# MLP tail: the last two down-projection chunks of the second half merged in PSUM, residual add moved to the vector engine, last row tile finished in two column halves

A Trainium2 kernel in raw Bass, reviewed for correctness before it was run.

## The reference

~~~python
import math
import jax, jax.numpy as jnp
from jax import lax
import numpy as np
D_MODEL = 1024
BATCH = 1
SEQ = 2048
DEPTH = 1
HEAD_DIM = 64
FOX_HEADS = 8
FOX_WIDTH = FOX_HEADS * HEAD_DIM
DIFF_HEADS = 4
DIFF_V_DIM = 2 * HEAD_DIM
DIFF_WIDTH = DIFF_HEADS * DIFF_V_DIM
DIFF_QK_WIDTH = DIFF_HEADS * 2 * HEAD_DIM
MIX_WIDTH = FOX_WIDTH + DIFF_WIDTH
D_FF = 4 * D_MODEL
Q_BLOCK = 128
RMS_EPS = 1e-6
FORGET_BIAS_INIT = 3.0
LAMBDA_INIT_STD = 0.1
IN_SPLITS = (FOX_WIDTH, FOX_WIDTH, FOX_WIDTH, FOX_HEADS, DIFF_QK_WIDTH, DIFF_QK_WIDTH, DIFF_WIDTH)
IN_COLS = sum(IN_SPLITS)
kernel_name = "hybrid_fox_diffattn_block"
def rmsnorm(x, g):
    xf = x.astype(jnp.float32)
    y = xf * lax.rsqrt(jnp.mean(xf * xf, axis=-1, keepdims=True) + RMS_EPS)
    return (y * g.astype(jnp.float32)).astype(x.dtype)
def lambda_init_fn(layer_idx):
    return 0.8 - 0.6 * math.exp(-0.3 * layer_idx)
def alibi_slopes(n_heads):
    return jnp.asarray(2.0 ** (-8.0 * np.arange(1, n_heads + 1) / n_heads), dtype=jnp.float32)
def sweep_query_blocks(step, seq):
    n_blocks = seq // Q_BLOCK
    out = lax.map(step, jnp.arange(n_blocks))
    out = jnp.moveaxis(out, 0, 1)
    return out.reshape(out.shape[0], seq, out.shape[-1])
def causal_positions(i, seq):
    q_pos = i * Q_BLOCK + jnp.arange(Q_BLOCK)
    k_pos = jnp.arange(seq)
    return q_pos, k_pos, k_pos[None, :] <= q_pos[:, None]
def forgetting_attention(q, k, v, f_logit):
    B, S, H, Dh = q.shape
    scale = Dh ** -0.5
    c = jnp.cumsum(jax.nn.log_sigmoid(f_logit.astype(jnp.float32)), axis=1)
    c = jnp.transpose(c, (0, 2, 1))
    def step(i):
        start = i * Q_BLOCK
        q_i = lax.dynamic_slice_in_dim(q, start, Q_BLOCK, axis=1)
        c_i = lax.dynamic_slice_in_dim(c, start, Q_BLOCK, axis=2)
        _, _, mask = causal_positions(i, S)
        s = jnp.einsum('bqhd,bkhd->bhqk', q_i, k).astype(jnp.float32) * scale
        s = s + c_i[..., :, None] - c[..., None, :]
        s = jnp.where(mask, s, -jnp.inf)
        p = jax.nn.softmax(s, axis=-1)
        o = jnp.einsum('bhqk,bkhd->bqhd', p.astype(v.dtype), v)
        return o.reshape(B, Q_BLOCK, H * Dh)
    return sweep_query_blocks(step, S)
def differential_attention(q, k, v, lam, g_sub, lam_init):
    B, S, H, _, Dh = q.shape
    Dv = v.shape[-1]
    scale = Dh ** -0.5
    slopes = alibi_slopes(H)
    def step(i):
        start = i * Q_BLOCK
        q_i = lax.dynamic_slice_in_dim(q, start, Q_BLOCK, axis=1)
        q_pos, k_pos, mask = causal_positions(i, S)
        dist = (q_pos[:, None] - k_pos[None, :]).astype(jnp.float32)
        bias = -slopes[:, None, None] * dist
        s = jnp.einsum('bqhnd,bkhnd->bhnqk', q_i, k).astype(jnp.float32) * scale
        s = s + bias[None, :, None]
        s = jnp.where(mask, s, -jnp.inf)
        p = jax.nn.softmax(s, axis=-1)
        a = p[:, :, 0] - lam * p[:, :, 1]
        o = jnp.einsum('bhqk,bkhd->bqhd', a.astype(v.dtype), v)
        o = rmsnorm(o, g_sub) * (1.0 - lam_init)
        return o.reshape(B, Q_BLOCK, H * Dv)
    return sweep_query_blocks(step, S)
def setup_inputs(seed: int = 0) -> dict:
    key = jax.random.key(seed)
    ks = jax.random.split(key, 16)
    f32 = jnp.float32
    def gain(k, n):
        return 1.0 + 0.02 * jax.random.normal(k, (DEPTH, n), f32)
    return {
        "x": jax.random.normal(ks[0], (BATCH, SEQ, D_MODEL), f32),
        "g_pre_mix": gain(ks[1], D_MODEL),
        "w_in": jax.random.normal(ks[2], (DEPTH, D_MODEL, IN_COLS), f32) * D_MODEL ** -0.5,
        "b_forget": FORGET_BIAS_INIT + 0.1 * jax.random.normal(ks[3], (DEPTH, FOX_HEADS), f32),
        "lambda_q1": LAMBDA_INIT_STD * jax.random.normal(ks[4], (DEPTH, HEAD_DIM), f32),
        "lambda_k1": LAMBDA_INIT_STD * jax.random.normal(ks[5], (DEPTH, HEAD_DIM), f32),
        "lambda_q2": LAMBDA_INIT_STD * jax.random.normal(ks[6], (DEPTH, HEAD_DIM), f32),
        "lambda_k2": LAMBDA_INIT_STD * jax.random.normal(ks[7], (DEPTH, HEAD_DIM), f32),
        "g_subln": gain(ks[8], DIFF_V_DIM),
        "w_out": jax.random.normal(ks[9], (DEPTH, MIX_WIDTH, D_MODEL), f32) * MIX_WIDTH ** -0.5,
        "g_post_mix": gain(ks[10], D_MODEL),
        "g_pre_mlp": gain(ks[11], D_MODEL),
        "w_up": jax.random.normal(ks[12], (DEPTH, D_MODEL, D_FF), f32) * D_MODEL ** -0.5,
        "w_down": jax.random.normal(ks[13], (DEPTH, D_FF, D_MODEL), f32) * D_FF ** -0.5,
        "g_post_mlp": gain(ks[14], D_MODEL),
    }
def reference(x, g_pre_mix, w_in, b_forget, lambda_q1, lambda_k1, lambda_q2, lambda_k2,
              g_subln, w_out, g_post_mix, g_pre_mlp, w_up, w_down, g_post_mlp):
    B, S, _ = x.shape
    split_idx = [int(v) for v in np.cumsum(IN_SPLITS)[:-1]]
    for l in range(DEPTH):
        h = rmsnorm(x, g_pre_mix[l])
        proj = jnp.einsum('bsd,dc->bsc', h, w_in[l])
        fq, fk, fv, f_logit, dq, dk, dv = jnp.split(proj, split_idx, axis=-1)
        f_logit = f_logit + b_forget[l]
        fox = forgetting_attention(
            fq.reshape(B, S, FOX_HEADS, HEAD_DIM),
            fk.reshape(B, S, FOX_HEADS, HEAD_DIM),
            fv.reshape(B, S, FOX_HEADS, HEAD_DIM),
            f_logit)
        lam_init = lambda_init_fn(l)
        lam = (jnp.exp(jnp.sum(lambda_q1[l].astype(jnp.float32) * lambda_k1[l].astype(jnp.float32)))
               - jnp.exp(jnp.sum(lambda_q2[l].astype(jnp.float32) * lambda_k2[l].astype(jnp.float32)))
               + lam_init)
        diff = differential_attention(
            dq.reshape(B, S, DIFF_HEADS, 2, HEAD_DIM),
            dk.reshape(B, S, DIFF_HEADS, 2, HEAD_DIM),
            dv.reshape(B, S, DIFF_HEADS, DIFF_V_DIM),
            lam, g_subln[l], lam_init)
        mix = jnp.einsum('bsc,cd->bsd', jnp.concatenate([fox, diff], axis=-1), w_out[l])
        x = x + rmsnorm(mix, g_post_mix[l])
        h = rmsnorm(x, g_pre_mlp[l])
        u = jnp.square(jax.nn.relu(jnp.einsum('bsd,df->bsf', h, w_up[l])))
        x = x + rmsnorm(jnp.einsum('bsf,fd->bsd', u, w_down[l]), g_post_mlp[l])
    return x
_drawn_inputs = setup_inputs
def setup_inputs(seed=0):
    import zlib
    import numpy as np
    out = dict(_drawn_inputs(seed))
    spreads = {}
    factors = {'b_forget': 23.312,
     'g_subln': 3.849,
     'g_post_mix': 10.567,
     'g_pre_mlp': 37.481,
     'g_post_mlp': 60.904}
    for name, (base, spread) in spreads.items():
        noise = np.random.default_rng([zlib.crc32(name.encode()), seed]).standard_normal(out[name].shape)
        drawn = base * np.exp(spread * noise) if base else spread * noise
        out[name] = __import__('jax').numpy.asarray(drawn.astype(out[name].dtype))
    for name, factor in factors.items():
        out[name] = (out[name] * factor).astype(out[name].dtype)
    return out
~~~

## The kernel before

This version passed the check below.

Parts that the change does not touch are left out, as marked.

~~~python
from collections import defaultdict, namedtuple
from contextlib import ExitStack
import concourse.bass as bass
from concourse import mybir
F32 = mybir.dt.float32
F32R = mybir.dt.float32r
ALU = mybir.AluOpType
ACT = mybir.ActivationFunctionType
AX = mybir.AxisListType
P = 128
D = 1024
S = 2048
KT = D // P
RT = S // P
HD = 64
DFF = 4 * D
EPS = 1e-6
FOX_HEADS = 8
DIFF_HEADS = 4
LAM_INIT = 0.2
LOGIT_COL = 3 * FOX_HEADS * HD
FOX, DIFF = 0, 1
ROOT = D ** -0.5
MASKED = -float(2 ** 100)
def f32(ap):
    return ap.bitcast(F32)
class Room:
    def __init__(self, nc, ctx, stage):
        self.nc, self.ctx, self.stage = nc, ctx, stage
    def sb(self, name, shape, dt=F32):
        return self.ctx.enter_context(self.nc.sbuf_tensor(f"{self.stage}_{name}", shape, dt))
# ... lines 32 to 35 left out
    def ps(self, name, shape):
        return self.ctx.enter_context(self.nc.psum_tensor(f"{self.stage}_{name}", shape, F32))
    def sem(self, name):
        return self.ctx.enter_context(self.nc.semaphore(f"{self.stage}_{name}"))
# ... lines 40 to 169 left out
def project(nc, keep, x, g_pre_mix, w_in, b_forget, lams, g_subln, qk, vals, q_rows, k_rows):
    H, D4 = FOX_HEADS, DIFF_HEADS
    SEGS = P // H
    SEG = S // SEGS
    XR = 3
    OR = 4
    logits = nc.dram_tensor("logits", [2, H, S], F32).ap()
# ... lines 177 to 204 left out
    with ExitStack() as ctx:
# ... lines 206 to 268 left out
        ROWS = 16 * 16
        GATES = 13
# ... lines 271 to 418 left out
        def _(act):
# ... lines 420 to 437 left out
            def store(job):
# ... lines 439 to 446 left out
                else:
                    act.dma_start(vals[job.n, :, job.rb * P:(job.rb + 1) * P, :].rearrange("i p c -> p i c"),
                                  src.rearrange("p (i c) -> p i c", c=256)).then_inc(stored[job.out % OR], 16)
            for t in range(3):
                square(t)
            act.wait_ge(wl_loaded, 16)
            act.activation(wl[:, :, 0:H], wl_raw[:, :, :], ACT.Copy).then_inc(wl_ready, 1)
            waiting = None
            for what, m, lo, hi in sequence:
                if what == "flip":
                    act.wait_ge(flipped, m + 1)
                    act.activation(held(0, m * P, P), pair(m), ACT.Copy).then_inc(h_hi_ready, 1)
                    if m + 3 < RT:
                        square(m + 3)
# ... lines 461 to 466 left out
                if job.out is not None:
                    if job.what != "logit":
                        act.wait_ge(multiplied, m + 1)
                        if job.out >= OR:
                            act.wait_ge(stored[job.out % OR], 16 * (job.out // OR))
                        act.activation(out_view(job, 0), acc_view(job), ACT.Copy, scale=scale_of(job))\
                            .then_inc(out_hi, 1)
# ... lines 474 to 476 left out
                if m == carry_job - 7:
                    act.wait_ge(gate_step, 3)
                    act.activation(e[:, :], az[:, :], ACT.Exp, scale=-1.0).then_inc(gate_act, 1)
                if m == carry_job + 4:
                    act.wait_ge(const_dve, 2)
# ... lines 482 to 489 left out
        def _(dve):
            def normalise(t):
                dve.wait_ge(rstd_step, 2 * t + 2)
                if t > 1:
                    dve.wait_ge(flipped, t - 1)
                dve.scalar_tensor_tensor(out=xn[:, t % 2, :], in0=xin[:, t % XR, :], scalar=rstd[:, t:t + 1],
                                         in1=gain[:, :], op0=ALU.mult, op1=ALU.mult).then_inc(xn_ready, 1)
            gates = [0]
            def link(ins):
# ... lines 499 to 504 left out
            for what, m, lo, hi in sequence:
# ... lines 506 to 515 left out
                if job.what == "logit":
                    dve.wait_ge(multiplied, m + 1)
                    if job.out >= OR:
                        dve.wait_ge(stored[job.out % OR], 16 * (job.out // OR))
                    dve.tensor_copy(f32(out_sb[0:2 * H, job.out % OR, 0:512]), acc[0:2 * H, job.bank, :])\
                        .then_inc(evacuated, 1)
# ... lines 522 to 556 left out
                if m == carry_job + 2:
# ... lines 558 to 562 left out
                    dve.wait_ge(const_dve, 1)
                    dve.tensor_reduce(keep.lam_s[:, 0:2], lam_v[:, :, 0, :], AX.X, ALU.add).then_inc(const_dve, 1)
                if m == carry_job + 6:
                    dve.wait_ge(const_act, 1)
# ... lines 567 to 621 left out
PROB_COLUMNS = 141 * 128
PRING = 4
TRING = 3
SETS = 6
ORING = 3
SPREAD_LAG, VAR_LAG, POW_LAG = 2, 3, 5
DVE_TILES = (0,)
# ... lines 629 to 721 left out
RUSH = {"score": -0.98, "max": -0.24, "corr": 0.23, "exp": 0.27, "fix": -0.06, "chain": -0.22, "mix": 0.63,
        "turn": 0.04, "hi": 0.14, "lo": -0.12, "pv": 0.25}
SPREAD, LEAD, EARLY = 1.31, 0.45, 0.94
# ... lines 725 to 869 left out
def attend(nc, keep, qk, vals, q_rows, k_rows, mixT, w_out, x):
# ... lines 871 to 908 left out
    with ExitStack() as ctx:
# ... lines 910 to 967 left out
        def wait_projected(eng):
            for s in range(4):
                eng.wait_ge(keep.stored[s], 16 * ((outs + 3 - s) // 4))
        @block.sync
        def _(sp):
            differential = False
            for what, arg in steps:
# ... lines 975 to 978 left out
                if what == "load_k":
                    u, p = arg
                    held = u - (2 if p < 2 else 1)
                    if held >= 0:
                        sp.wait_ge(scored, max(sc.g for sc in scores if blocks[sc.b].u == held
                                               and sc.lo < 512 * (p + 1) and sc.lo + sc.width > 512 * p) + 1)
                    if u or p >= 2:
                        load_keys(sp, u, p, k_slot(u, p), keep, qk, k_rows)
                elif what == "load_q":
                    if arg.qb >= 2:
                        sp.wait_ge(scored, max(sc.g for sc in scores if blocks[sc.b].qb == arg.qb - 2) + 1)
                        load_query(sp, arg, keep, qk, q_rows)
                elif what == "load_v":
                    u, p = arg
                    held = u - (2 if p < 2 else 1)
                    if held >= 0:
                        sp.wait_ge(p_used, max(t.n for t in turns if blocks[t.b].u == held and t.j // 4 == p) + 1)
                    sp.dma_start(f32(v_sb[:, k_slot(u, p)]),
                                 vals[u % 2, u // 2, 512 * p:512 * p + 512, :].rearrange("(t k) c -> k t c", k=P))\
# ... lines 998 to 1003 left out
                elif what == "fetch":
# ... lines 1005 to 1008 left out
                    elif name == "x":
                        sp.dma_start(keep.xin[n][:, :], x[0, bass.ts(turned_tile(n), P), :])\
                          .then_inc(keep.x_loaded[n], 16)
                    else:
                        for s in range(ORING):
# ... lines 1014 to 1018 left out
        def _(pool):
# ... lines 1020 to 1024 left out
            for what, arg in steps:
# ... lines 1026 to 1033 left out
                elif what == "mix" and arg[1] not in DVE_TILES:
# ... lines 1035 to 1039 left out
                    if keys > 1024:
# ... lines 1041 to 1043 left out
                        pool.tensor_tensor(one[:, 0:1024], one[:, 0:1024],
                                           factor[:, par, a, 1:2].to_broadcast([P, 1024]), ALU.mult).then_inc(mixed, 1)
                        pool.wait_ge(mixed, base - 3)
                        pool.tensor_tensor(probs[:, at + 1024:at + keys], probs[:, at + 1024:at + keys],
                                           one[:, 1024:keys], ALU.add).then_inc(mixed, 1)
                        pool.wait_ge(mixed, base - 2)
                        pool.wait_ge(fixed, fix_no[arg])
                        pool.tensor_tensor(probs[:, at:at + 1024], probs[:, at:at + 1024], one[:, 0:1024],
                                           ALU.add).then_inc(mixed, 1)
                    else:
                        pool.tensor_tensor(one[:, 0:keys], one[:, 0:keys],
                                           factor[:, par, a, 0:1].to_broadcast([P, keys]), ALU.mult).then_inc(mixed, 1)
                        pool.wait_ge(mixed, base - 1)
                        pool.tensor_tensor(probs[:, at:at + keys], probs[:, at:at + keys], one[:, 0:keys],
                                           ALU.add).then_inc(mixed, 1)
                elif what == "rows":
                    b, par = arg, arg.n % SETS
# ... lines 1061 to 1078 left out
                    else:
# ... lines 1080 to 1082 left out
                        if d >= 4:
                            pool.wait_ge(x_free, ring_at["var", diffs[d - 4]] + 1)
                        pool.tensor_tensor(squares[:, d % 4, :], sums, sums, ALU.mult).then_inc(squared, 1)
                elif what == "o_pow":
                    q = arg.qb
# ... lines 1088 to 1092 left out
        def _(act):
            first_hi = next(arg for what, arg in steps if what == "hi")
            for what, arg in steps:
# ... lines 1096 to 1100 left out
                elif what == "exp":
# ... lines 1102 to 1118 left out
                    act.activation(out, ps_s[:, sc.g % 2, 0:sc.width], ACT.Exp, bias=bias,
                                   accum_out=rsum[:, par, sc.a, s, sc.part:sc.part + 1]).then_inc(exped, 1)
                elif what == "hi":
                    t, at = arg, ring_at["turn", arg]
# ... lines 1123 to 1129 left out
                elif what == "o_half":
                    f = fox_no[arg.n]
                    act.wait_ge(p_used, last_turn[arg.n].n + 1)
                    if arg.n:
                        act.wait_ge(o_free, arg.n)
                    act.activation(o_half[:, :], ps_o[64:P, :], ACT.Copy).then_inc(o_half_ready, 1)
                elif what == "o_sq":
                    d = diff_no[arg.n]
                    act.wait_ge(p_used, last_turn[arg.n].n + 1)
                    if d:
                        act.wait_ge(x_ready, ring_at["var", diffs[d - 1]] + 1)
                    act.activation(o_sq[:, :], ps_o[:, :], ACT.Square).then_inc(o_squared, 1)
        @block.vector
        def _(dve):
            links = [0]
            def link(ins, needed=True):
                links[0] += 1
                ins.then_inc(chained, 1)
                if needed:
                    dve.wait_ge(chained, links[0])
            for what, arg in steps:
                if what == "max":
                    sc, par, s = arg, arg.b % SETS, side(arg)
                    dve.wait_ge(scored, sc.g + 1)
                    dve.tensor_reduce(nmax[:, par, sc.a, s, sc.part:sc.part + 1], ps_s[:, sc.g % 2, 0:sc.width], AX.X,
                                      ALU.max, negate=True).then_inc(maxed, 1)
                    if sc.part == 1:
                        dve.wait_ge(maxed, sc.g + 1)
# ... lines 1158 to 1183 left out
                elif what == "mix" and arg[1] in DVE_TILES:
# ... lines 1185 to 1188 left out
                    if keys > 1024:
                        dve.scalar_tensor_tensor(out=probs[:, at + 1024:at + keys], in0=one[:, 1024:keys],
                                                 scalar=factor[:, par, a, 0:1], in1=probs[:, at + 1024:at + keys],
                                                 op0=ALU.mult, op1=ALU.add).then_inc(mixed_dve, 1)
                        dve.wait_ge(fixed, fix_no[arg])
                    low = min(keys, 1024)
# ... lines 1195 to 1198 left out
                elif what == "o_add":
# ... lines 1200 to 1202 left out
                    if arg.kind == FOX:
                        dve.wait_ge(o_half_ready, fox_no[n] + 1)
                        dve.tensor_tensor(o_sb[64 * arg.s:64 * arg.s + 64, q % ORING, :], ps_o[0:64, :], o_half[:, :],
                                          ALU.add).then_inc(o_free, 1)
                    else:
                        dve.wait_ge(o_squared, diff_no[n] + 1)
# ... lines 1209 to 1216 left out
                elif what == "o_var":
# ... lines 1218 to 1222 left out
                    dve.scalar_tensor_tensor(out=var[:, :], in0=squares[:, d % 4, :], scalar=EPS,
                                             in1=ps_t[:, at % TRING, 0:4], op0=ALU.mult, op1=ALU.add).then_inc(x_free, 1)
        @block.tensor
        def _(pe):
# ... lines 1227 to 1317 left out
def mix_out(nc, ctx, keep, mixT, x, g_post_mix, g_pre_mlp, x2, h2T, rows_hi, rows_lo, w_up):
# ... lines 1319 to 1351 left out
    LAST = RT // 2
# ... lines 1353 to 1362 left out
    def sync(sp):
# ... lines 1364 to 1366 left out
        for lo, hi, shift in ((0, LAST - 3, 4), (LAST - 3, LAST - 1, 4 - RT)):
# ... lines 1368 to 1374 left out
            with sp.Fori(lo, hi) as i:
                for s in range(2):
# ... lines 1377 to 1380 left out
                    sp.wait_ge(y_step, 2 * (t - 1))
                    sp.dma_start(xin[s][:, :], x[0, bass.ts(t + shift, P), :]).then_inc(x_loaded[s], 16)
    def gpsimd(pool):
        pool.memset(power[:, :], -0.5).then_inc(const_ready, 1)
        pool.memset(eps[:, :], EPS).then_inc(const_ready, 1)
        pool.wait_ge(const_ready, 2)
        def scale(t):
            for n in range(2):
                pool.wait_ge(ss_ready, 2 * t + n + 1)
                pool.tensor_tensor(ss[:, n, bass.ds(t, 1)], ss[:, n, bass.ds(t, 1)], eps[:, :], ALU.add)\
                    .then_inc(rstd_step, 1)
                pool.wait_ge(rstd_step, 4 * t + 2 * n + 1)
                pool.tensor_tensor(rstd[:, n, bass.ds(t, 1)], ss[:, n, bass.ds(t, 1)], power[:, :],
                                   ALU.pow).then_inc(rstd_step, 1)
        with pool.Fori(0, RT - 1) as t:
            scale(t)
# ... lines 1397 to 1401 left out
    def scalar(act):
# ... lines 1403 to 1405 left out
        def tile(i, s, t):
# ... lines 1407 to 1409 left out
            act.activation(xn[s][:, :], acc[:, s, :], ACT.Square, scale=ROOT, accum_out=ss[:, 0, bass.ds(t, 1)])\
               .then_inc(ss_ready, 1)
            act.wait_ge(y_step, 2 * t + 2)
            act.activation(xn[s][:, :], y[s][:, :], ACT.Square, scale=ROOT, accum_out=ss[:, 1, bass.ds(t, 1)])\
               .then_inc(ss_ready, 1)
            act.dma_start(x2[bass.ts(t, P), :], y[s][:, :]).then_inc(x2_stored[s], 16)
        def keep_hi(i, s, t, resident):
# ... lines 1417 to 1419 left out
            act.activation(kept(t, s, h_hi, rows_hi, resident),
                           flip[:, s, :].rearrange("p (k r) -> p k r", r=P), ACT.Copy).then_inc(h_hi_ready, 1)
            if not resident:
                act.wait_ge(h_ready, t + 3)
# ... lines 1424 to 1427 left out
        for k in range(KT):
            act.wait_ge(w_loaded[k], 16)
            act.activation(w_hi[:, k, :], w_raw[k], ACT.Copy).then_inc(w_hi_ready, 1)
        keep.wait_mixed(act)
        tile(0, 0, 0)
# ... lines 1433 to 1438 left out
        for f in range(2):
            act.wait_ge(keep.first_loaded[f], 16)
            act.activation(h_hi[f][:, :, :], keep.raw_lo[f][:, :, :], ACT.Copy).then_inc(keep.up_hi_ready, 1)
        tile(LAST - 1, 1, RT - 1)
        keep_hi(LAST - 1, 0, RT - 2, True)
        keep_hi(LAST - 1, 1, RT - 1, True)
    def vector(dve):
# ... lines 1446 to 1454 left out
        def norms(i, s, t):
            dve.wait_ge(rstd_step, 4 * t + 2)
            dve.wait_ge(x2_stored[s], 16 * (i + 1))
            dve.scalar_tensor_tensor(out=y[s][:, :], in0=acc[:, s, :], scalar=rstd[:, 0, bass.ds(t, 1)],
                                     in1=g_post[:, :], op0=ALU.mult, op1=ALU.mult).then_inc(y_step, 1)
            dve.wait_ge(x_loaded[s], 16 * (i + 1))
            dve.wait_ge(y_step, 2 * t + 1)
            dve.tensor_tensor(y[s][:, :], y[s][:, :], xin[s][:, :], ALU.add).then_inc(y_step, 1)
        def pre_norm(i, s, t):
            dve.wait_ge(rstd_step, 4 * t + 4)
            dve.scalar_tensor_tensor(out=xn[s][:, :], in0=y[s][:, :], scalar=rstd[:, 1, bass.ds(t, 1)],
                                     in1=g_pre[:, :], op0=ALU.mult, op1=ALU.mult).then_inc(xn_ready, 1)
        def keep_lo(s, t, resident):
            dve.wait_ge(h_hi_ready, t + 1)
# ... lines 1469 to 1529 left out
def mlp(nc, ctx, keep, mix, h_hi, h_lo, h2T, w_up, w_down, x2, g_post_mlp, out):
    SW = S // 2
    ST = SW // P
    FC = 256
    FT = FC // P
    NC = DFF // FC
    RB = SW // 512
    UB = FT * RB
    YB = ST * D // 512
    XS = 4
    r = Room(nc, ctx, "ml")
    r.start_at(128)
    y, u_hi, u_lo, up_raw, dn_raw = keep.sums, keep.u_hi, keep.u_lo, keep.up_raw, keep.dn_raw
    up_hi = r.sb("up_hi", [P, KT, FC], F32R)
    up_lo = r.sb("up_lo", [P, KT, FC], F32R)
    dn_hi = r.sb("dn_hi", [P, FT, D], F32R)
    dn_lo = r.sb("dn_lo", [P, FT, D], F32R)
    relu = r.sb("relu", [P, 2, 512])
    gain = r.sb("gain", [P, D])
    xres = r.sb("xres", [P, XS, D])
    junk = r.sb("junk", [P, D])
    power = r.sb("power", [P, 1])
    ss = r.sb("ss", [P, 2 * ST])
    rstd = r.sb("rstd", [P, 2 * ST])
    ps_u = r.ps("ps_u", [P, 4, 512])
    ps_y = r.ps("ps_y", [P, 4, 512])
    const_ready = r.sem("const_ready")
    gain_loaded = r.sem("gain_loaded")
    h_loaded = [r.sem(f"h_loaded{rb}") for rb in range(RB)]
    up_loaded = r.sem("up_loaded")
    dn_loaded = r.sem("dn_loaded")
    up_hi_ready = keep.up_hi_ready
    up_lo_ready = keep.up_lo_ready
    dn_hi_ready = r.sem("dn_hi_ready")
    dn_lo_ready = r.sem("dn_lo_ready")
    up_done = r.sem("up_done")
    dn_done = r.sem("dn_done")
    relued = r.sem("relued")
    u_step = r.sem("u_step")
    y_added = r.sem("y_added")
    y_cleared = r.sem("y_cleared")
    ss_ready = r.sem("ss_ready")
    rstd_step = r.sem("rstd_step")
    x_loaded = [r.sem(f"x_loaded{s}") for s in range(XS)]
    y_normed = r.sem("y_normed")
    out_ready = r.sem("out_ready")
    last_ready = r.sem("last_ready")
    stored = [r.sem(f"stored{s}") for s in range(XS)]
    block = ctx.enter_context(nc.Block())
    first_hi, first_lo = keep.h_hi, keep.h_lo
    early = [(f, rb) for rb in range(RB) for f in range(FT)]
    up_v = w_up.rearrange("o (k p) f -> p (o k) f", p=P)
    dn_v = w_down.rearrange("o (k p) d -> p (o k) d", p=P)
    by_half = [(t, half) for half in range(2) for t in range(ST)]
    by_tile = [(t, half) for half in range(2) for t in range(ST // 2)] + \
              [(t, half) for t in range(ST // 2, ST) for half in range(2)]
    def sweeps(eng, up, down):
        up(0, 0, 0)
        for w in range(2):
            with eng.Fori(0, NC // 2 - 1) as i:
                up(w, 2 * i + 1, 1)
                down(w, 2 * i, 0)
                up(w, 2 * i + 2, 0)
                down(w, 2 * i + 1, 1)
            up(w, NC - 1, 1)
            down(w, NC - 2, 0)
            down(w, NC - 1, 1)
            if w == 0:
                up(1, 0, 0)
    def row(n):
        return ((1 - n // ST) * ST + n % ST) * P
    def block_of(n, b):
        return early[b] if isinstance(n, int) and n == 0 else (b // RB, b % RB)
    def first(c):
        return isinstance(c, int) and c == 0
    def final(c):
        return isinstance(c, int) and c == NC - 1
    def finished(t):
        return max(by_tile.index((t, half)) for half in range(2)) + 1
    @block.sync
    def _(sp):
        sp.sem_inc(up_loaded, 16)
        def load_up(n, c):
            sp.wait_ge(up_lo_ready, FT * (n + 1))
            sp.dma_start(up_raw[:, :, :], up_v[:, :, bass.ds(c * FC, FC)]).then_inc(up_loaded, 16)
        def load_h():
            for rb in range(RB):
                rows = slice(rb * 512, (rb + 1) * 512)
                for z, dst in enumerate((h_hi, h_lo)):
                    for k in range(0, KT, 2):
                        sp.dma_start(f32(dst[:, k:k + 2, rows]),
                                     h2T[z, k:k + 2, :, rows].rearrange("k p n -> p k n"))\
                          .then_inc(h_loaded[rb], 16)
        def load_x(n):
            if n >= XS:
                sp.wait_ge(stored[n % XS], 16 * (n // XS))
            sp.dma_start(xres[:, n % XS, :], x2[row(n):row(n) + P, :]).then_inc(x_loaded[n % XS], 16)
        def store(n):
            if n % ST == ST - 1:
                sp.wait_ge(last_ready, n // ST + 1)
            else:
                sp.wait_ge(out_ready, n - n // ST + 1)
            at = turned_tile(row(n) // P) * P
            sp.dma_start(out[0, at:at + P, :], xres[:, n % XS, :]).then_inc(stored[n % XS], 16)
        def up(w, c, s):
            n = w * NC + c
            if not final(c) and not (first(c) and w):
                load_up(n + 1, c + 1)
            if first(c) and w == 0:
                sp.wait_ge(mix.xn_ready, RT + 2)
                for s in range(2):
                    sp.wait_ge(mix.x2_stored[s], 16 * (RT // 2 + 1))
        def down(w, c, s):
            n = w * NC + c
            sp.wait_ge(dn_lo_ready, 2 * n + 2)
            sp.dma_start(dn_raw[:, :, :], dn_v[:, bass.ds(c * FT, FT), :]).then_inc(dn_loaded, 16)
            if final(c):
                for t in range(XS - 1):
                    load_x(w * ST + t)
                if w == 0:
                    load_up(NC, 0)
                    sp.wait_ge(up_done, UB + UB * NC)
                    load_h()
                    load_up(NC + 1, 1)
                for t in range(ST):
                    if t + XS - 1 < ST:
                        load_x(w * ST + t + XS - 1)
                    store(w * ST + t)
        mix.sync(sp)
        sp.wait_ge(mix.multiplied, RT + 2)
        sp.dma_start(gain[:, :], g_post_mlp[0:1, :].to_broadcast([P, D])).then_inc(gain_loaded, 16)
        sweeps(sp, up, down)
        for s in range(XS):
            sp.wait_ge(stored[s], 16 * (2 * ST // XS))
    @block.gpsimd
    def _(pool):
        pool.sem_inc(up_lo_ready, FT)
        pool.sem_inc(dn_lo_ready, 2)
        pool.memset(power[:, :], -0.5).then_inc(const_ready, 1)
        def lo_up(n):
            for f in range(FT):
                cols = slice(f * P, (f + 1) * P)
                pool.wait_ge(up_hi_ready, FT * n + f + 1)
                pool.tensor_tensor(up_lo[:, :, cols], up_raw[:, :, cols], f32(up_hi[:, :, cols]),
                                   ALU.subtract).then_inc(up_lo_ready, 1)
        def lo_down(n):
            for half in range(2):
                cols = slice(half * 512, (half + 1) * 512)
                pool.wait_ge(dn_hi_ready, 2 * n + half + 1)
                pool.tensor_tensor(dn_lo[:, :, cols], dn_raw[:, :, cols], f32(dn_hi[:, :, cols]),
                                   ALU.subtract).then_inc(dn_lo_ready, 1)
        def up(w, c, s):
            n = w * NC + c
            if first(c):
                lo_up(n + 1)
            else:
                lo_down(n - 1)
        def add_residual(n):
            t = n % ST
            if t < ST - 1:
                pool.wait_ge(x_loaded[n % XS], 16 * (n // XS + 1))
                pool.wait_ge(y_normed, n + 1)
                pool.tensor_tensor(xres[:, n % XS, :], xres[:, n % XS, :], y[:, t, :], ALU.add)\
                    .then_inc(out_ready, 1)
            if n < ST:
                if t < ST - 1:
                    pool.wait_ge(out_ready, n + 1)
                else:
                    pool.wait_ge(last_ready, 1)
                pool.memset(y[:, t, :], 0.0).then_inc(y_cleared, 1)
        def down(w, c, s):
            n = w * NC + c
            if not final(c):
                if not isinstance(c, int) or w == 0:
                    lo_up(n + 2)
                return
            lo_down(n)
            for t in range(ST):
                m = w * ST + t
                pool.wait_ge(ss_ready, m + 1)
                pool.tensor_scalar(ss[:, m:m + 1], ss[:, m:m + 1], EPS, None, ALU.add).then_inc(rstd_step, 1)
                pool.wait_ge(rstd_step, 2 * m + 1)
                pool.tensor_tensor(rstd[:, m:m + 1], ss[:, m:m + 1], power[:, :], ALU.pow)\
                    .then_inc(rstd_step, 1)
                if t:
                    add_residual(m - 1)
            add_residual(w * ST + ST - 1)
        pool.wait_ge(const_ready, 1)
        mix.gpsimd(pool)
        pool.wait_ge(mix.multiplied, RT + 2)
        pool.wait_ge(mix.xn_ready, RT + 2)
        for s in range(2):
            pool.wait_ge(mix.x2_stored[s], 16 * (RT // 2 + 1))
        for t in range(ST):
            pool.memset(y[:, t, :], 0.0).then_inc(y_cleared, 1)
        sweeps(pool, up, down)
    @block.scalar
    def _(act):
        act.sem_inc(relued, 4)
        def hi_up(n, f, early=False):
            cols = slice(f * P, (f + 1) * P)
            act.wait_ge(up_loaded, 16 * (n + 1))
            if early:
                act.wait_ge(up_done, UB * n + RB * (f + 1))
            else:
                act.wait_ge(up_done, UB * (n + 1))
            act.activation(up_hi[:, :, cols], up_raw[:, :, cols], ACT.Copy).then_inc(up_hi_ready, 1)
        def hi_down(n, early):
            act.wait_ge(dn_loaded, 16 * (n + 1))
            for half in range(2):
                cols = slice(half * 512, (half + 1) * 512)
                if early and half == 0:
                    act.wait_ge(dn_done, YB * (n + 1) + ST)
                elif early or half == 0:
                    act.wait_ge(dn_done, YB * (n + 2))
                act.activation(dn_hi[:, :, cols], dn_raw[:, :, cols], ACT.Copy).then_inc(dn_hi_ready, 1)
        def up(w, c, s):
            n = w * NC + c
            if not first(c):
                hi_down(n - 1, False)
            for b in range(UB):
                g = n * UB + b
                act.wait_ge(up_done, g + 1 + UB)
                act.wait_ge(u_step, 3 * g + 3)
                act.activation(relu[:, b % 2, :], ps_u[:, b % 4, :], ACT.Relu).then_inc(relued, 1)
                if first(c) and b % RB == RB - 1:
                    hi_up(n + 1, b // RB, early=True)
        def down(w, c, s):
            n = w * NC + c
            if not final(c):
                if not isinstance(c, int) or w == 0:
                    for f in range(FT):
                        hi_up(n + 2, f)
                return
            hi_down(n, True)
            for t in range(ST):
                m = w * ST + t
                act.wait_ge(y_added, 4 + YB * n + finished(t))
                if m:
                    act.wait_ge(ss_ready, m)
                act.activation(junk[:, :], y[:, t, :], ACT.Square, scale=ROOT, accum_out=ss[:, m:m + 1])\
                   .then_inc(ss_ready, 1)
        mix.scalar(act)
        sweeps(act, up, down)
    @block.vector
    def _(dve):
        dve.sem_inc(u_step, 6)
        dve.sem_inc(y_added, 4)
        def up(w, c, s):
            n = w * NC + c
            for b in range(UB):
                g = n * UB + b
                f, rb = block_of(n, b)
                rows = slice(rb * 512, (rb + 1) * 512)
                dve.wait_ge(relued, g + 5)
                if b == 0:
                    dve.wait_ge(dn_done, YB * (n + 1))
                dve.tensor_tensor(relu[:, b % 2, :], relu[:, b % 2, :], relu[:, b % 2, :], ALU.mult)\
                   .then_inc(u_step, 1)
                dve.wait_ge(u_step, 3 * g + 7)
                dve.tensor_copy(u_hi[:, s, f, rows], relu[:, b % 2, :]).then_inc(u_step, 1)
                dve.wait_ge(u_step, 3 * g + 8)
                dve.tensor_tensor(u_lo[:, s, f, rows], relu[:, b % 2, :], f32(u_hi[:, s, f, rows]),
                                  ALU.subtract).then_inc(u_step, 1)
        def normalise(w, t):
            n = w * ST + t
            dve.wait_ge(rstd_step, 2 * n + 2)
            dve.scalar_tensor_tensor(out=y[:, t, :], in0=y[:, t, :], scalar=rstd[:, n:n + 1],
                                     in1=gain[:, :], op0=ALU.mult, op1=ALU.mult).then_inc(y_normed, 1)
        def down(w, c, s):
            n = w * NC + c
            if not isinstance(c, int):
                dve.wait_ge(y_cleared, ST * (w + 1))
            normed = 0
            for b, (t, half) in enumerate(by_tile if final(c) else by_half):
                g = n * YB + b
                cols = slice(half * 512, (half + 1) * 512)
                dve.wait_ge(dn_done, g + 1 + 2 * YB)
                dve.wait_ge(y_added, g + 4)
                dve.tensor_tensor(y[:, t, cols], y[:, t, cols], ps_y[:, b % 4, :], ALU.add)\
                   .then_inc(y_added, 1)
                if final(c) and finished(normed) + 3 <= b:
                    normalise(w, normed)
                    normed += 1
            if final(c):
                for t in range(normed, ST):
                    normalise(w, t)
                m = w * ST + ST - 1
                dve.wait_ge(x_loaded[m % XS], 16 * (m // XS + 1))
                dve.wait_ge(y_normed, m + 1)
                dve.tensor_tensor(xres[:, m % XS, :], xres[:, m % XS, :], y[:, ST - 1, :], ALU.add)\
                   .then_inc(last_ready, 1)
        mix.vector(dve)
        dve.wait_ge(gain_loaded, 16)
        sweeps(dve, up, down)
    @block.tensor
    def _(pe):
        pe.sem_inc(up_done, UB)
        pe.sem_inc(dn_done, 2 * YB)
        def up(w, c, s):
            n = w * NC + c
            for b in range(UB):
                g = n * UB + b
                f, rb = block_of(n, b)
# ... lines 1834 to 1836 left out
                if rb == 0:
                    pe.wait_ge(up_hi_ready, FT * n + f + 1)
                    pe.wait_ge(up_lo_ready, FT * (n + 1) + f + 1)
                if first(c) and w and f == 0:
                    pe.wait_ge(h_loaded[rb], 16 * KT)
                if first(c) and w == 0:
                    up_h, up_l = first_hi[f][:, :, :], first_lo[f][:, :, :]
                    pe.wait_ge(mix.y_step, 2 * (RT - 2 + rb) + 1)
                    pe.wait_ge(mix.h_ready, RT // 2 + 4 * (rb + 1) + 2)
                pe.wait_ge(relued, g + 1)
                for k in range(KT):
                    if first(c) and w == 0 and b == 1 and k == KT // 2:
                        mix.last_flip(pe)
                    pe.matmul(ps_u[:, b % 4, :], up_h[:, k], h_hi[:, k, rows], start=(k == 0), stop=False)
                    pe.matmul(ps_u[:, b % 4, :], up_h[:, k], h_lo[:, k, rows], start=False, stop=False)
                    last = pe.matmul(ps_u[:, b % 4, :], up_l[:, k], h_hi[:, k, rows],
                                     start=False, stop=(k == KT - 1))
                last.then_inc(up_done, 1)
        def down(w, c, s):
            n = w * NC + c
            pe.wait_ge(u_step, 6 + 3 * UB * (n + 1))
            arrived = 0
            for b, (t, half) in enumerate(by_tile if final(c) else by_half):
                g = n * YB + b
                cols = slice(half * 512, (half + 1) * 512)
                rows = slice(t * P, (t + 1) * P)
                if half == arrived:
                    pe.wait_ge(dn_hi_ready, 2 * n + half + 1)
                    pe.wait_ge(dn_lo_ready, 2 * n + half + 3)
                    arrived += 1
                pe.wait_ge(y_added, g + 1)
                for f in range(FT):
                    pe.matmul(ps_y[:, b % 4, :], u_hi[:, s, f, rows], dn_hi[:, f, cols],
                              start=(f == 0), stop=False)
                    pe.matmul(ps_y[:, b % 4, :], u_hi[:, s, f, rows], dn_lo[:, f, cols],
                              start=False, stop=False)
                    last = pe.matmul(ps_y[:, b % 4, :], u_lo[:, s, f, rows], dn_hi[:, f, cols],
                                     start=False, stop=(f == FT - 1))
                last.then_inc(dn_done, 1)
        mix.tensor(pe)
        sweeps(pe, up, down)
def hybrid_block(nc, x, g_pre_mix, w_in, b_forget, lambda_q1, lambda_k1, lambda_q2, lambda_k2,
                 g_subln, w_out, g_post_mix, g_pre_mlp, w_up, w_down, g_post_mlp, out):
    qk = nc.dram_tensor("qk", [16, 2, P, S], F32).ap()
    vals = nc.dram_tensor("vals", [2, 4, S, 256], F32).ap()
    q_rows = nc.dram_tensor("q_rows", [4, FOX_HEADS + DIFF_HEADS, S], F32).ap()
    k_rows = nc.dram_tensor("k_rows", [4, FOX_HEADS + DIFF_HEADS, S], F32).ap()
    mixT = nc.dram_tensor("mixT", [KT, P, S], F32).ap()
    x2 = nc.dram_tensor("x2", [S, D], F32).ap()
    h2T = nc.dram_tensor("h2T", [2, KT, P, S // 2], F32).ap()
    with ExitStack() as ctx:
# ... lines 1888 to 1897 left out
_INS = ["x", "g_pre_mix", "w_in", "b_forget", "lambda_q1", "lambda_k1", "lambda_q2", "lambda_k2",
        "g_subln", "w_out", "g_post_mix", "g_pre_mlp", "w_up", "w_down", "g_post_mlp"]
def kernel(**inputs):
# ... lines 1901 to 1906 left out
    for name in _INS:
        a = _np.ascontiguousarray(inputs[name])
        arrays[f"in_{name}_dram"] = a
        args.append(nc.dram_tensor(f"in_{name}_dram", a.shape, _mybir.dt.from_np(a.dtype), kind="ExternalInput").ap())
    args.append(nc.dram_tensor("out_0_dram", (1, S, D), _mybir.dt.float32, kind="ExternalOutput").ap())
# ... lines 1912 to 1915 left out
~~~

## The change

The change shortens the end of the MLP. In the second half, chunks 14 and 15 of the down projection accumulate into one PSUM group per block, so the vector engine adds them to `y` once; the last chunk's split weights go into the up-projection buffers, which are idle by then. The vector engine now adds the residual straight after each normalisation, leaving gpsimd only the rstd arithmetic and the clearing of `y`. The last row tile is squared, scaled and stored in two halves of 512 columns, with the gain multiplied in before rstd is known.

~~~diff
--- before.py
+++ after.py
@@ -1548,9 +1548,9 @@
     gain = r.sb("gain", [P, D])
     xres = r.sb("xres", [P, XS, D])
     junk = r.sb("junk", [P, D])
     power = r.sb("power", [P, 1])
-    ss = r.sb("ss", [P, 2 * ST])
+    ss = r.sb("ss", [P, 2 * ST + 1])
     rstd = r.sb("rstd", [P, 2 * ST])
     ps_u = r.ps("ps_u", [P, 4, 512])
     ps_y = r.ps("ps_y", [P, 4, 512])
     const_ready = r.sem("const_ready")
@@ -1572,9 +1572,9 @@
     rstd_step = r.sem("rstd_step")
     x_loaded = [r.sem(f"x_loaded{s}") for s in range(XS)]
     y_normed = r.sem("y_normed")
     out_ready = r.sem("out_ready")
-    last_ready = r.sem("last_ready")
+    y_scaled = r.sem("y_scaled")
     stored = [r.sem(f"stored{s}") for s in range(XS)]
     block = ctx.enter_context(nc.Block())
     first_hi, first_lo = keep.h_hi, keep.h_lo
     early = [(f, rb) for rb in range(RB) for f in range(FT)]
@@ -1582,8 +1582,10 @@
     dn_v = w_down.rearrange("o (k p) d -> p (o k) d", p=P)
     by_half = [(t, half) for half in range(2) for t in range(ST)]
     by_tile = [(t, half) for half in range(2) for t in range(ST // 2)] + \
               [(t, half) for t in range(ST // 2, ST) for half in range(2)]
+    last_blocks = (by_tile, [(t, half) for t in range(ST) for half in range(2)])
+    end_hi, end_lo = (t[:, :, :].rearrange("p k c -> p (k c)").rearrange("p (f d) -> p f d", f=FT) for t in (up_hi, up_lo))
     def sweeps(eng, up, down):
         up(0, 0, 0)
         for w in range(2):
             with eng.Fori(0, NC // 2 - 1) as i:
@@ -1603,10 +1605,12 @@
     def first(c):
         return isinstance(c, int) and c == 0
     def final(c):
         return isinstance(c, int) and c == NC - 1
-    def finished(t):
-        return max(by_tile.index((t, half)) for half in range(2)) + 1
+    def finished(w, t):
+        return max(last_blocks[w].index((t, half)) for half in range(2)) + 1
+    def base(n, w, c):
+        return (n - 1 if w and final(c) else n) * YB
     @block.sync
     def _(sp):
         sp.sem_inc(up_loaded, 16)
         def load_up(n, c):
@@ -1624,13 +1628,16 @@
             if n >= XS:
                 sp.wait_ge(stored[n % XS], 16 * (n // XS))
             sp.dma_start(xres[:, n % XS, :], x2[row(n):row(n) + P, :]).then_inc(x_loaded[n % XS], 16)
         def store(n):
-            if n % ST == ST - 1:
-                sp.wait_ge(last_ready, n // ST + 1)
-            else:
-                sp.wait_ge(out_ready, n - n // ST + 1)
             at = turned_tile(row(n) // P) * P
+            if n == 2 * ST - 1:
+                for half in range(2):
+                    cols = slice(half * 512, (half + 1) * 512)
+                    sp.wait_ge(out_ready, n + half + 1)
+                    sp.dma_start(out[0, at:at + P, cols], xres[:, n % XS, cols]).then_inc(stored[n % XS], 16)
+                return
+            sp.wait_ge(out_ready, n + 1)
             sp.dma_start(out[0, at:at + P, :], xres[:, n % XS, :]).then_inc(stored[n % XS], 16)
         def up(w, c, s):
             n = w * NC + c
             if not final(c) and not (first(c) and w):
@@ -1659,9 +1666,9 @@
         sp.wait_ge(mix.multiplied, RT + 2)
         sp.dma_start(gain[:, :], g_post_mlp[0:1, :].to_broadcast([P, D])).then_inc(gain_loaded, 16)
         sweeps(sp, up, down)
         for s in range(XS):
-            sp.wait_ge(stored[s], 16 * (2 * ST // XS))
+            sp.wait_ge(stored[s], 16 * (2 * ST // XS + (1 if s == XS - 1 else 0)))
     @block.gpsimd
     def _(pool):
         pool.sem_inc(up_lo_ready, FT)
         pool.sem_inc(dn_lo_ready, 2)
@@ -1671,50 +1678,50 @@
                 cols = slice(f * P, (f + 1) * P)
                 pool.wait_ge(up_hi_ready, FT * n + f + 1)
                 pool.tensor_tensor(up_lo[:, :, cols], up_raw[:, :, cols], f32(up_hi[:, :, cols]),
                                    ALU.subtract).then_inc(up_lo_ready, 1)
-        def lo_down(n):
+        def lo_down(n, hi=dn_hi, lo=dn_lo):
             for half in range(2):
                 cols = slice(half * 512, (half + 1) * 512)
                 pool.wait_ge(dn_hi_ready, 2 * n + half + 1)
-                pool.tensor_tensor(dn_lo[:, :, cols], dn_raw[:, :, cols], f32(dn_hi[:, :, cols]),
+                pool.tensor_tensor(lo[:, :, cols], dn_raw[:, :, cols], f32(hi[:, :, cols]),
                                    ALU.subtract).then_inc(dn_lo_ready, 1)
         def up(w, c, s):
             n = w * NC + c
             if first(c):
                 lo_up(n + 1)
             else:
                 lo_down(n - 1)
-        def add_residual(n):
-            t = n % ST
-            if t < ST - 1:
-                pool.wait_ge(x_loaded[n % XS], 16 * (n // XS + 1))
-                pool.wait_ge(y_normed, n + 1)
-                pool.tensor_tensor(xres[:, n % XS, :], xres[:, n % XS, :], y[:, t, :], ALU.add)\
-                    .then_inc(out_ready, 1)
-            if n < ST:
-                if t < ST - 1:
-                    pool.wait_ge(out_ready, n + 1)
-                else:
-                    pool.wait_ge(last_ready, 1)
-                pool.memset(y[:, t, :], 0.0).then_inc(y_cleared, 1)
         def down(w, c, s):
             n = w * NC + c
             if not final(c):
                 if not isinstance(c, int) or w == 0:
                     lo_up(n + 2)
                 return
-            lo_down(n)
+            if w == 0:
+                lo_down(n)
+            else:
+                lo_down(n, end_hi, end_lo)
             for t in range(ST):
                 m = w * ST + t
                 pool.wait_ge(ss_ready, m + 1)
                 pool.tensor_scalar(ss[:, m:m + 1], ss[:, m:m + 1], EPS, None, ALU.add).then_inc(rstd_step, 1)
                 pool.wait_ge(rstd_step, 2 * m + 1)
+                done = 2 * m + 2
+                if m == 2 * ST - 1:
+                    pool.wait_ge(ss_ready, m + 2)
+                    pool.tensor_tensor(ss[:, m:m + 1], ss[:, m:m + 1], ss[:, m + 1:m + 2], ALU.add)\
+                        .then_inc(rstd_step, 1)
+                    pool.wait_ge(rstd_step, done)
                 pool.tensor_tensor(rstd[:, m:m + 1], ss[:, m:m + 1], power[:, :], ALU.pow)\
                     .then_inc(rstd_step, 1)
-                if t:
-                    add_residual(m - 1)
-            add_residual(w * ST + ST - 1)
+                if w == 0 and t:
+                    clear(t - 1)
+            if w == 0:
+                clear(ST - 1)
+        def clear(t):
+            pool.wait_ge(out_ready, t + 1)
+            pool.memset(y[:, t, :], 0.0).then_inc(y_cleared, 1)
         pool.wait_ge(const_ready, 1)
         mix.gpsimd(pool)
         pool.wait_ge(mix.multiplied, RT + 2)
         pool.wait_ge(mix.xn_ready, RT + 2)
@@ -1733,8 +1740,14 @@
                 act.wait_ge(up_done, UB * n + RB * (f + 1))
             else:
                 act.wait_ge(up_done, UB * (n + 1))
             act.activation(up_hi[:, :, cols], up_raw[:, :, cols], ACT.Copy).then_inc(up_hi_ready, 1)
+        def hi_last(n):
+            act.wait_ge(dn_loaded, 16 * (n + 1))
+            act.wait_ge(up_done, UB * (n + 2))
+            for half in range(2):
+                cols = slice(half * 512, (half + 1) * 512)
+                act.activation(end_hi[:, :, cols], dn_raw[:, :, cols], ACT.Copy).then_inc(dn_hi_ready, 1)
         def hi_down(n, early):
             act.wait_ge(dn_loaded, 16 * (n + 1))
             for half in range(2):
                 cols = slice(half * 512, (half + 1) * 512)
@@ -1760,16 +1773,21 @@
                 if not isinstance(c, int) or w == 0:
                     for f in range(FT):
                         hi_up(n + 2, f)
                 return
-            hi_down(n, True)
+            if w == 0:
+                hi_down(n, True)
+            else:
+                hi_last(n)
             for t in range(ST):
                 m = w * ST + t
-                act.wait_ge(y_added, 4 + YB * n + finished(t))
-                if m:
-                    act.wait_ge(ss_ready, m)
-                act.activation(junk[:, :], y[:, t, :], ACT.Square, scale=ROOT, accum_out=ss[:, m:m + 1])\
-                   .then_inc(ss_ready, 1)
+                parts = ((0, D),) if m < 2 * ST - 1 else ((0, 512), (512, D))
+                for p, (lo, hi) in enumerate(parts):
+                    act.wait_ge(y_added, 4 + base(n, w, c) + finished(w, t) - (len(parts) - 1 - p))
+                    if m + p:
+                        act.wait_ge(ss_ready, m + p)
+                    act.activation(junk[:, lo:hi], y[:, t, lo:hi], ACT.Square, scale=ROOT,
+                                   accum_out=ss[:, m + p:m + p + 1]).then_inc(ss_ready, 1)
         mix.scalar(act)
         sweeps(act, up, down)
     @block.vector
     def _(dve):
@@ -1795,31 +1813,46 @@
             n = w * ST + t
             dve.wait_ge(rstd_step, 2 * n + 2)
             dve.scalar_tensor_tensor(out=y[:, t, :], in0=y[:, t, :], scalar=rstd[:, n:n + 1],
                                      in1=gain[:, :], op0=ALU.mult, op1=ALU.mult).then_inc(y_normed, 1)
+            dve.wait_ge(x_loaded[n % XS], 16 * (n // XS + 1))
+            dve.wait_ge(y_normed, n + 1)
+            dve.tensor_tensor(xres[:, n % XS, :], xres[:, n % XS, :], y[:, t, :], ALU.add).then_inc(out_ready, 1)
+        def normalise_last():
+            n, t = 2 * ST - 1, ST - 1
+            for half in range(2):
+                cols = slice(half * 512, (half + 1) * 512)
+                dve.wait_ge(y_added, 4 + YB * (2 * NC - 2) + 2 * t + half + 1)
+                dve.tensor_tensor(relu[:, half, :], y[:, t, cols], gain[:, cols], ALU.mult).then_inc(y_scaled, 1)
+            dve.wait_ge(x_loaded[n % XS], 16 * (n // XS + 1))
+            dve.wait_ge(rstd_step, 2 * n + 3)
+            for half in range(2):
+                cols = slice(half * 512, (half + 1) * 512)
+                dve.wait_ge(y_scaled, half + 1)
+                dve.scalar_tensor_tensor(out=xres[:, n % XS, cols], in0=relu[:, half, :], scalar=rstd[:, n:n + 1],
+                                         in1=xres[:, n % XS, cols], op0=ALU.mult, op1=ALU.add).then_inc(out_ready, 1)
         def down(w, c, s):
+            if w and isinstance(c, int) and not final(c):
+                return
             n = w * NC + c
             if not isinstance(c, int):
                 dve.wait_ge(y_cleared, ST * (w + 1))
             normed = 0
-            for b, (t, half) in enumerate(by_tile if final(c) else by_half):
-                g = n * YB + b
+            for b, (t, half) in enumerate(last_blocks[w] if final(c) else by_half):
+                g = base(n, w, c) + b
                 cols = slice(half * 512, (half + 1) * 512)
                 dve.wait_ge(dn_done, g + 1 + 2 * YB)
                 dve.wait_ge(y_added, g + 4)
                 dve.tensor_tensor(y[:, t, cols], y[:, t, cols], ps_y[:, b % 4, :], ALU.add)\
                    .then_inc(y_added, 1)
-                if final(c) and finished(normed) + 3 <= b:
+                if final(c) and finished(w, normed) + (0 if w else 3) <= b:
                     normalise(w, normed)
                     normed += 1
             if final(c):
-                for t in range(normed, ST):
+                for t in range(normed, ST - w):
                     normalise(w, t)
-                m = w * ST + ST - 1
-                dve.wait_ge(x_loaded[m % XS], 16 * (m // XS + 1))
-                dve.wait_ge(y_normed, m + 1)
-                dve.tensor_tensor(xres[:, m % XS, :], xres[:, m % XS, :], y[:, ST - 1, :], ALU.add)\
-                   .then_inc(last_ready, 1)
+                if w:
+                    normalise_last()
         mix.vector(dve)
         dve.wait_ge(gain_loaded, 16)
         sweeps(dve, up, down)
     @block.tensor
@@ -1851,29 +1884,50 @@
                     pe.matmul(ps_u[:, b % 4, :], up_h[:, k], h_lo[:, k, rows], start=False, stop=False)
                     last = pe.matmul(ps_u[:, b % 4, :], up_l[:, k], h_hi[:, k, rows],
                                      start=False, stop=(k == KT - 1))
                 last.then_inc(up_done, 1)
+        def block_product(b, s, t, cols, hi, lo, start, stop):
+            rows = slice(t * P, (t + 1) * P)
+            for f in range(FT):
+                pe.matmul(ps_y[:, b % 4, :], u_hi[:, s, f, rows], hi[:, f, cols],
+                          start=(start and f == 0), stop=False)
+                pe.matmul(ps_y[:, b % 4, :], u_hi[:, s, f, rows], lo[:, f, cols],
+                          start=False, stop=False)
+                last = pe.matmul(ps_y[:, b % 4, :], u_lo[:, s, f, rows], hi[:, f, cols],
+                                 start=False, stop=(stop and f == FT - 1))
+            return last
         def down(w, c, s):
             n = w * NC + c
+            if w and isinstance(c, int):
+                if final(c):
+                    down_last(n)
+                return
             pe.wait_ge(u_step, 6 + 3 * UB * (n + 1))
             arrived = 0
-            for b, (t, half) in enumerate(by_tile if final(c) else by_half):
+            for b, (t, half) in enumerate(last_blocks[w] if final(c) else by_half):
                 g = n * YB + b
-                cols = slice(half * 512, (half + 1) * 512)
-                rows = slice(t * P, (t + 1) * P)
                 if half == arrived:
                     pe.wait_ge(dn_hi_ready, 2 * n + half + 1)
                     pe.wait_ge(dn_lo_ready, 2 * n + half + 3)
                     arrived += 1
                 pe.wait_ge(y_added, g + 1)
-                for f in range(FT):
-                    pe.matmul(ps_y[:, b % 4, :], u_hi[:, s, f, rows], dn_hi[:, f, cols],
-                              start=(f == 0), stop=False)
-                    pe.matmul(ps_y[:, b % 4, :], u_hi[:, s, f, rows], dn_lo[:, f, cols],
-                              start=False, stop=False)
-                    last = pe.matmul(ps_y[:, b % 4, :], u_lo[:, s, f, rows], dn_hi[:, f, cols],
-                                     start=False, stop=(f == FT - 1))
-                last.then_inc(dn_done, 1)
+                block_product(b, s, t, slice(half * 512, (half + 1) * 512), dn_hi, dn_lo, True, True)\
+                    .then_inc(dn_done, 1)
+        def down_last(n):
+            both = [(b, p) for p in range(2) for b in range(4)] + [(b, p) for b in range(4, YB) for p in range(2)]
+            for b, p in both:
+                t, half = last_blocks[1][b]
+                cols = slice(half * 512, (half + 1) * 512)
+                if b == 0:
+                    pe.wait_ge(u_step, 6 + 3 * UB * (n + p))
+                if b < 2:
+                    pe.wait_ge(dn_hi_ready, 2 * (n - 1 + p) + half + 1)
+                    pe.wait_ge(dn_lo_ready, 2 * (n - 1 + p) + half + 3)
+                if p == 0:
+                    pe.wait_ge(y_added, (n - 1) * YB + b + 1)
+                    block_product(b, 0, t, cols, dn_hi, dn_lo, True, False)
+                else:
+                    block_product(b, 1, t, cols, end_hi, end_lo, False, True).then_inc(dn_done, 1)
         mix.tensor(pe)
         sweeps(pe, up, down)
 def hybrid_block(nc, x, g_pre_mix, w_in, b_forget, lambda_q1, lambda_k1, lambda_q2, lambda_k2,
                  g_subln, w_out, g_post_mix, g_pre_mlp, w_up, w_down, g_post_mlp, out):
~~~

## The check

The check is the build for the chip, then a run in the instruction-level simulator with its race detector on. The run must end, and the outputs must be finite and agree with the reference within bounds. The ways it can end:

A. it passes
B. a data race: two accesses to the same memory (SBUF, PSUM or DRAM) that nothing orders, a PSUM bank conflict among them
C. a semaphore race: a wait that different increments can meet, or an increment or clear that is not ordered with a wait and can change what the wait sees
D. deadlock or hang: instructions wait on each other for ever, whether the build finds the cycle, the simulator stops, or the run times out
E. NaN or inf turns up in an output or on the way
F. wrong values: finite, but they differ from the reference by more than the check allows
G. a read of memory that was never written or still holds another tile's data, or an access out of bounds
H. the build refuses the kernel: no space, an operand or instruction that the hardware rules do not allow, or a check of the builder such as low-precision accumulation
I. the chip stops the program with an error

## The review, before the run

Constants: ST=8, NC=16, UB=4, YB=16, FT=2, XS=4. The merged step is n=31.

**Reuse of `up_hi`/`up_lo` as `end_hi`/`end_lo`.** This is the riskiest new aliasing.
- Shape: 8×256 = 2×1024 columns, F32R kept.
- The writer of `end_hi` is `hi_last(31)`, which waits `up_done` ≥ 4·33 = 132. The preset 4 plus 32 chunks of 4 is exactly 132, so every up matmul has finished reading.
- No later `hi_up` exists: in `down`, for w=1 and integer c, scalar skips it and gpsimd skips `lo_up`.
- Gpsimd writes `end_lo` after `dn_hi_ready` 63 and 64, which follow that `up_done` wait. Its own earlier reads of `up_hi` are ordered through `up_lo_ready`, the tensor engine and `up_done`.

**`dn_raw`, `dn_hi`, `dn_lo`.** The load for n=31 waits `dn_lo_ready` ≥ 64, which means chunk 30's low parts are done. `hi_down(30)` waits `dn_done` ≥ 512 = 32+30·16, so chunk 29 is finished. Nothing overwrites `dn_hi` afterwards.

**PSUM groups in `down_last`.**
- Blocks 0–3 open four groups in four separate banks with p=0 and close them with p=1. Later blocks run p=0 then p=1. `start` is set only at p=0, f=0, and the groups open at the same time lie in separate banks, so no group clears another's bits.
- Bank reuse: p=0 waits `y_added` ≥ 480+b+1, and 4+480 is present at entry. Block 4 needs 485, which the add of block 0 supplies.
- `dn_done` rises only on p=1, to 513+b. The vector engine waits `g + 1 + 2 * YB` with g=480+b, also 513+b.
- Weight waits: p=0 needs `dn_hi_ready` 61/62 and `dn_lo_ready` 63/64; p=1 needs 63/64 and 65/66. All match.
- u slots: chunk 30 is in slot 0 (`u_step` 378) and chunk 31 in slot 1 (390). Neither is rewritten.

**Statistics.**
- Scalar waits `y_added` 484+2t+2. For the last tile it waits 499, then 500.
- `ss_ready` reaches 16 and 17, and `ss` has 17 columns. Gpsimd raises `rstd_step` to 31 (EPS), 32 (sum of halves) and 33 (pow). `normalise_last` waits 2·15+3 = 33. EPS is added once.

**`out_ready`, `y_cleared`.**
- Only the vector engine now raises `out_ready`: 1–15 in `normalise`, 16 and 17 in `normalise_last`. The stores wait n+1, and for the last tile 16 and 17.
- `clear(t)` waits t+1, after the residual add has read `y`. The w=1 loop waits `y_cleared` 16, and 8+8 arrive.

**Deadlock, w=0.** The vector engine normalises tiles 0–5 after blocks 8, 9, 10, 11, 13 and 15, then 6 and 7. Gpsimd's `clear(t-1)` needs only a normalisation whose rstd is already out. Tile 3's x load sits behind `load_up(17)`, which needs `up_lo_ready` 36. That comes from `lo_up(16)` in gpsimd's `down(0,14)`, before any clear.

**Deadlock, w=1.** `normalise(t)` runs after block 2t+2, when `y_added` is 484+2t+3. Scalar's wait is already met. Tile 6 falls at b=14, and `range(7, 7)` is empty, so tile 7 goes only to `normalise_last`.

**`xres` and stores.** `load_x(15)` waits `stored[3]` ≥ 48, met by tiles 3, 7 and 11. The last tile's two stores bring it to 80, and the final wait is 16·5. The first store reads columns that the second vector write does not touch.

**`relu` as scratch.** Its last users are chunk 31's squares and splits. The tensor engine waited for `u_step` 390 before any `dn_done` that the vector engine then waited on. Scalar reads `y[:, 7]` alongside, but `normalise_last` only reads `y` too.

**Numerics.** (y·gain)·rstd + x is the same formula. Summing two chunks in PSUM changes only rounding order.

**Least trusted.** The place is the four interleaved open groups together with the aliased weights in `down_last`. The bank, flag and count arithmetic closes there. A smaller unknown is the four extra bytes of `ss`, since `start_at` and the neighbouring allocations are not visible. Only `rstd` follows `ss` in that room.

Chances: A 92%, B 2%, C 1%, D 1%, E 0.5%, F 1.5%, G 0.5%, H 1%, I 0.5%.
Forecast: A.

## The result

The version passed the check. It also gave the right result on a Trainium2 chip.

## Why

Every reused buffer in the new tail has a wait that covers its old users, and every renumbered semaphore count agrees between its two ends. No run with a part left out is shown, so this rests on the printed code and on the pass. What each slip named below would do was not run.

**Weights held in the up buffers.** `hi_last(31)` writes `end_hi` over `up_hi`. Two waits in the scalar stream order this: the last `act.wait_ge(up_done, g + 1 + UB)` of `up(1, 15)`, with g = 127, and `act.wait_ge(up_done, UB * (n + 2))` in `hi_last`. Both are 132. The count starts at 4 and rises by 4 for each of 32 chunks, so 132 means that the last up matmul is done. With `UB * (n + 1)`, as in `hi_up`, the second wait would be 128, and the order would rest on the first alone. Gpsimd writes `end_lo` only after `dn_hi_ready` 63 and 64, which scalar raises behind these waits.

**One PSUM group over two chunks.** Blocks 0 to 3 take chunk 30 first and chunk 31 second, in four separate banks. From block 4 on, the two products are adjacent. In `down_last`, `start=(start and f == 0)` is true only on the first matmul of chunk 30's product. A start on chunk 31 would overwrite chunk 30's sum. `dn_done` rises only on the second product, so the vector engine cannot read a half sum. `pe.wait_ge(y_added, (n - 1) * YB + b + 1)` protects a bank from its next use: block 4 needs 485, which the add of block 0 brings.

**Counts after sixteen fewer adds.** `base` returns 480 instead of 496 for the merged step. `y_added` therefore ends at 4 + 480 + 16 = 500, and scalar's last waits are 499 and 500. With `n * YB` the wait for the first tile of that half would be 502, which never comes.

**The last tile's extra step.** Its rstd takes three gpsimd steps. `rstd_step` goes to 31 after EPS, 32 after the sum of the two halves and 33 after the power. `normalise_last` waits for `2 * n + 3`, which is 33. The ordinary `normalise` would wait for 32 and could read `rstd` before the power had written it. `range(normed, ST - w)` keeps the tile out of that path.

**The residual add on the vector engine.** `out_ready` now has one producer, in tile order, and reaches 15 before the last tile adds 16 and 17. In the first half, gpsimd's `clear(t - 1)` comes after the power for tile t in code order. The vector engine's normalisation of tile t-1 needs from this gpsimd loop only an rstd that it finished a step earlier, so no cycle closes between these two. The clear also waits for `out_ready`, which follows the residual add's read of `y`.

**The x loads in the first half.** The load of tile 3 follows `load_up(NC + 1, 1)` in the sync stream, which needs `up_lo_ready` 36. That comes from gpsimd's `lo_up(16)`, ahead of its clears.

**The split store.** Slot 3 receives tiles 3, 7 and 11 and two halves of tile 15, which makes 80. The final wait for that slot is 16·5. A wait left at 64 could have been met with part of the last tile still in flight.

The evidence does not settle how much time the change saves. It does not show the left-out lines of the earlier stages, on whose final counts the first up chunk depends, nor how far the values lay from the bounds.

## On a chip

The simulator follows one timing, and the result reports a right answer on a Trainium2 chip without saying how many runs there were; other timings rest on the waits in the code. PSUM state left by an earlier kernel is no concern for these groups: the Trainium skill's page "PSUM — Partial Sum Buffer" says that a kernel inherits such bits, and the code starts every merged group with `start=True`.

## The review in hindsight

The forecast was right. The deciding steps were the numbers: `up_done` 132 before `end_hi` is written, `dn_done` 513+b on both sides, `y_added` ending at 500, and `rstd_step` 33 against `2 * n + 3`.

One link was left short. The review says of `up_lo_ready` 36: "That comes from `lo_up(16)` in gpsimd's `down(0,14)`, before any clear." It does not say what `lo_up(16)` itself waits for. It needs scalar's `hi_up(16)`, which needs `load_up(NC, 0)`, and sync issues that only in its own `down(0,15)`. No cycle arises, because sync's waits ahead of that load are `dn_lo_ready` 32 and `up_lo_ready` 34. Gpsimd supplies them from `lo_down(14)` in `up(0,15)` and from `lo_up(15)` in `down(0,13)`, both ahead of `lo_up(16)`. The conclusion stands, but a deadlock check should follow such a chain to its end.

## What to carry to other kernels

When two accumulation steps are merged into one, recompute every count downstream of the removed increments, on the waiting side and the raising side alike, through to the last value. When an idle buffer is borrowed for new data, find the waits ahead of the new write that imply that its earlier readers and writers are done, those earlier in the same engine's stream included, and check their numbers including any preset. When one item of a series takes an extra step on a shared semaphore, check that its consumer waits for the later value. When a store is split in two, raise the final wait by the extra increment.
